# A change to a kernel

A Trainium2 kernel in Tile. Each change is traced through the code before it is run; then its result is given, and at the end why.

## The reference

~~~python
import numpy as np
def setup_inputs():
    batch, n_q_heads, n_kv_heads, seq, head_dim = (8, 8, 2, 1024, 64)
    return {'q': np.random.randn(batch, n_q_heads, seq, head_dim).astype(np.float32) * 0.1, 'k': np.random.randn(batch, n_kv_heads, seq, head_dim).astype(np.float32) * 0.1, 'v': np.random.randn(batch, n_kv_heads, seq, head_dim).astype(np.float32) * 0.1}
def reference(q: np.ndarray, k: np.ndarray, v: np.ndarray) -> np.ndarray:
    n_q_heads = q.shape[1]
    n_kv_heads = k.shape[1]
    heads_per_group = n_q_heads // n_kv_heads
    head_dim = q.shape[-1]
    scale = 1.0 / np.sqrt(head_dim)
    output = np.zeros_like(q)
    for g in range(n_kv_heads):
        q_start = g * heads_per_group
        q_end = q_start + heads_per_group
        q_group = q[:, q_start:q_end, :, :].copy()
        k_group = k[:, g:g + 1, :, :].copy()
        v_group = v[:, g:g + 1, :, :].copy()
        scores = scale * np.matmul(q_group, k_group.transpose(0, 1, 3, 2))
        scores_max = np.max(scores, axis=-1, keepdims=True)
        attn = np.exp(scores - scores_max)
        attn = attn / (np.sum(attn, axis=-1, keepdims=True) + 1e-08)
        output[:, q_start:q_end, :, :] = np.matmul(attn, v_group)
    return output.astype(np.float32)
import numpy as _np_drawn
_drawn = setup_inputs
def setup_inputs():
    _np_drawn.random.seed(158817809)
    return _drawn()
~~~

## The kernel

This version passes the check below.

~~~python
import math
from contextlib import ExitStack
import concourse.bass as bass
import concourse.tile as tile
from concourse import bass_utils, mybir
from concourse._compat import with_exitstack
from concourse.masks import make_identity
def _hi16(ap: bass.AP) -> bass.AP:
    b = ap.bitcast(mybir.dt.bfloat16)
    return b[..., 1::2]
@with_exitstack
def kernel_body(
    ctx: ExitStack,
    tc: tile.TileContext,
    q: bass.AP,
    k: bass.AP,
    v: bass.AP,
    out: bass.AP,
):
    nc = tc.nc
    FP32 = mybir.dt.float32
    BF16 = mybir.dt.bfloat16
    AF = mybir.ActivationFunctionType
    ALU = mybir.AluOpType
    B, H, S, D = q.shape
    G = k.shape[1]
    HPG = H // G
    NPAIR = H // 2
    NKC = S // 128
    NSC = S // 128
    QBS = 512
    NQB = S // QBS
    NQS = QBS // 128
    CPERW = 3
    NCELL = 2 * NQB * NKC
    scale = 1.0 / math.sqrt(D)
    const_pool = ctx.enter_context(tc.tile_pool(name="constp", bufs=1))
    qstage_pool = ctx.enter_context(tc.tile_pool(name="qstage", bufs=2 * NSC))
    kstage_pool = ctx.enter_context(tc.tile_pool(name="kstage", bufs=2 * NSC))
    vstage_pool = ctx.enter_context(tc.tile_pool(name="vstage", bufs=2 * G))
    qT_pool = ctx.enter_context(tc.tile_pool(name="qTpool", bufs=2 * NPAIR))
    kT_pool = ctx.enter_context(tc.tile_pool(name="kTpool", bufs=2))
    pT_pool = ctx.enter_context(tc.tile_pool(name="pTpool", bufs=16))
    ostage_pool = ctx.enter_context(tc.tile_pool(name="ostage", bufs=4))
    recip_pool = ctx.enter_context(tc.tile_pool(name="recip", bufs=4))
    spool = ctx.enter_context(tc.tile_pool(name="spsum", bufs=2, space=bass.MemoryType.PSUM))
    opool = ctx.enter_context(tc.tile_pool(name="opsum", bufs=1, space=bass.MemoryType.PSUM))
    tpool = ctx.enter_context(tc.tile_pool(name="tpsum", bufs=1, space=bass.MemoryType.PSUM))
    ident = const_pool.tile([128, 128], BF16)
    make_identity(nc, ident)
    def load_stage(b):
        kstage = []
        qstage = []
        for sc in range(NSC):
            ks = kstage_pool.tile([128, G, D], FP32, name="kstage")
            nc.sync.dma_start(
                out=ks,
                in_=k[b].rearrange("g (sc p) d -> sc p g d", p=128)[sc],
            )
            kstage.append(ks)
            qstage.append(qstage_pool.tile([128, H, D], FP32, name="qstage"))
        for j in range(NPAIR):
            eng = nc.gpsimd if j % 2 == 0 else nc.sync
            for sc in range(NSC):
                eng.dma_start(
                    out=qstage[sc][:, 2 * j : 2 * j + 2, :],
                    in_=q[b, j::NPAIR].rearrange(
                        "h (sc p) d -> sc p h d", p=128
                    )[sc],
                )
        vt = []
        for g in range(G):
            vs = vstage_pool.tile([128, NKC, D + 1], FP32, name="vstage")
            nc.vector.memset(vs[:, :, D], 1.0)
            nc.sync.dma_start(
                out=vs[:, :, 0:D],
                in_=v[b, g].rearrange("(c p) d -> p c d", p=128),
            )
            vt.append(vs)
        return qstage, kstage, vt
    def transpose_group(stages, lo, name_pool):
        tp = tpool.tile([128, NSC, 128], BF16, name="tpsum")
        for sc in range(NSC):
            nc.tensor.transpose(
                tp[:, sc, :], _hi16(stages[sc])[:, lo : lo + 2, :], ident
            )
        dst = name_pool.tile([128, NSC, 128], BF16, name="xT")
        nc.vector.tensor_copy(out=dst, in_=tp)
        return dst
    def prologue_transposes(qstage, kstage):
        kT = transpose_group(kstage, 0, kT_pool)
        qT = [transpose_group(qstage, 2 * j, qT_pool) for j in range(NPAIR)]
        return qT, kT
    NCELLS = B * NPAIR * NCELL
    def cell_of(gc):
        side = gc % 2
        c = (gc // 2) % NKC
        qb = (gc // (2 * NKC)) % NQB
        pair = (gc // NCELL) % NPAIR
        b = gc // (NCELL * NPAIR)
        return b, pair, side, qb, c
    def score_wave(gw, qT, kT):
        cells = list(range(gw * CPERW, min((gw + 1) * CPERW, NCELLS)))
        n = len(cells)
        sps = spool.tile([128, CPERW, QBS], FP32, name="spsum")
        with tc.high_priority(offset=1 << 20):
            for slot, gc in enumerate(cells):
                b, pair, side, qb, c = cell_of(gc)
                nc.tensor.matmul(
                    sps[:, slot, :],
                    lhsT=kT[b][side * D : (side + 1) * D, c, :],
                    rhs=qT[(b, pair)][
                        side * D : (side + 1) * D, qb * NQS : (qb + 1) * NQS, :
                    ],
                    start=True,
                    stop=True,
                )
        pt = pT_pool.tile([128, CPERW, QBS], BF16, name="pt")
        nc.scalar.activation(
            out=pt[:, 0:n, :], in_=sps[:, 0:n, :], func=AF.Exp, scale=scale
        )
        return pt
    def output_block(b, pair, side, qb, pts, vt):
        g = side
        h = pair + side * NPAIR
        ops = opool.tile([128, NQS, D + 1], FP32, name="opsum")
        base = ((b * NPAIR + pair) * NQB + qb) * NKC * 2 + side
        for qs in range(NQS):
            for c in range(NKC):
                gc = base + 2 * c
                nc.tensor.matmul(
                    ops[:, qs, :],
                    lhsT=pts[gc // CPERW][
                        :, gc % CPERW, qs * 128 : (qs + 1) * 128
                    ],
                    rhs=_hi16(vt[b][g][:, c, :]),
                    start=(c == 0),
                    stop=(c == NKC - 1),
                )
        rec = recip_pool.tile([128, NQS], FP32, name="rec")
        nc.vector.reciprocal(out=rec, in_=ops[:, :, D])
        ost = ostage_pool.tile([128, NQS, D], FP32, name="ost")
        nc.vector.tensor_tensor(
            out=ost,
            in0=ops[:, :, 0:D],
            in1=rec.unsqueeze(2).to_broadcast([128, NQS, D]),
            op=ALU.mult,
        )
        (nc.gpsimd if (qb + side) % 2 else nc.sync).dma_start(
            out=out[b, h].rearrange("(qs p) d -> p qs d", p=128)[
                :, qb * NQS : (qb + 1) * NQS, :
            ],
            in_=ost,
        )
    NGW = (NCELLS + CPERW - 1) // CPERW
    ready_after = {}
    for b in range(B):
        for pair in range(NPAIR):
            for side in range(2):
                for qb in range(NQB):
                    last = (((b * NPAIR + pair) * NQB + qb) * NKC + NKC - 1) * 2 + side
                    ready_after.setdefault(last // CPERW, []).append(
                        (b, pair, side, qb)
                    )
    staged = {0: load_stage(0)}
    qT = {}
    kT = {}
    vt = {}
    pts = {}
    done_prologue = set()
    for gw in range(NGW):
        for b0 in {cell_of(gc)[0] for gc in
                   range(gw * CPERW, min((gw + 1) * CPERW, NCELLS))}:
            if b0 in done_prologue:
                continue
            done_prologue.add(b0)
            qTb, kTb = prologue_transposes(staged[b0][0], staged[b0][1])
            for pair in range(NPAIR):
                qT[(b0, pair)] = qTb[pair]
            kT[b0] = kTb
            vt[b0] = staged[b0][2]
            if b0 + 1 < B:
                staged[b0 + 1] = load_stage(b0 + 1)
        pts[gw] = score_wave(gw, qT, kT)
        for blk in ready_after.get(gw, ()):
            output_block(*blk, pts, vt)
_INS = ['q', 'k', 'v']
_OUTS = [((8, 8, 1024, 64), 'float32')]
def kernel(**inputs):
    import numpy as _np
    import concourse.bacc as _bacc
    import concourse.tile as _tile
    from concourse import mybir as _mybir
    from concourse.bass_utils import run_bass_kernel_spmd as _run
    nc = _bacc.Bacc("TRN2", target_bir_lowering=False, num_devices=1)
    arrays, args = {}, []
    for name in _INS:
        a = _np.ascontiguousarray(inputs[name])
        if a.dtype.kind in "iu":
            a = a.astype(_np.int64)
        arrays[f"in_{name}_dram"] = a
        args.append(nc.dram_tensor(f"in_{name}_dram", a.shape, _mybir.dt.from_np(a.dtype), kind="ExternalInput").ap())
    for i, (shape, dtype) in enumerate(_OUTS):
        dt = _mybir.dt.from_np(_np.dtype(dtype))
        args.append(nc.dram_tensor(f"out_{i}_dram", shape, dt, kind="ExternalOutput").ap())
    with _tile.TileContext(nc) as tc:
        kernel_body(tc, *args)
    r = _run(nc, [arrays], core_ids=[0])
    got = tuple(r.results[0][f"out_{i}_dram"] for i in range(len(_OUTS)))
    return got[0]
~~~

## The check

Each version is built for the chip and then run in the instruction-level simulator with its race detector on. The run must end, and the outputs must be finite and agree with the reference within bounds. A version can fail by a data race, a semaphore race, a deadlock, NaN or inf, wrong values, a read of memory that it has not written, or a refusal by the build. The simulator fills memory that was never written with NaN and refuses most reads of bytes that still belong to an earlier tile. Tile gives a tile its slot at its first write; tiles of one tag take their slots in the order in which the code first writes them, while other ready work may be reordered; a deadlock over slots is found when the kernel is built. The race detector takes semaphore waits and drains, with what follows from them, as order. Queue order serves between TensorE's matmuls and transposes, except in the row-tile case below; on another engine it does not order a compute instruction's write after an earlier compute instruction's read, whatever the distance. It also counts as data races, when nothing orders them, two engines on one PSUM bank and 32-partition quadrant, reads included; two matmuls from different row tiles of one tiling mode into one bank and quadrant; and two Pool instructions in which different Q7 cores both read or both write the same 16 partitions, the cores being counted from each operand's start partition. A wait on an engine's compute instruction covers its earlier compute instructions. Most reads of SBUF or PSUM bytes last written under another tensor's name are refused, padding included.

## Change 1, to the kernel above

~~~diff
--- before.py
+++ after.py
@@ -4,10 +4,6 @@
 import concourse.tile as tile
 from concourse import bass_utils, mybir
 from concourse._compat import with_exitstack
-from concourse.masks import make_identity
-def _hi16(ap: bass.AP) -> bass.AP:
-    b = ap.bitcast(mybir.dt.bfloat16)
-    return b[..., 1::2]
 @with_exitstack
 def kernel_body(
     ctx: ExitStack,
@@ -24,166 +20,157 @@
     ALU = mybir.AluOpType
     B, H, S, D = q.shape
     G = k.shape[1]
-    HPG = H // G
-    NPAIR = H // 2
+    NPAIR = H // G
     NKC = S // 128
-    NSC = S // 128
     QBS = 512
     NQB = S // QBS
     NQS = QBS // 128
-    CPERW = 3
-    NCELL = 2 * NQB * NKC
     scale = 1.0 / math.sqrt(D)
-    const_pool = ctx.enter_context(tc.tile_pool(name="constp", bufs=1))
-    qstage_pool = ctx.enter_context(tc.tile_pool(name="qstage", bufs=2 * NSC))
-    kstage_pool = ctx.enter_context(tc.tile_pool(name="kstage", bufs=2 * NSC))
-    vstage_pool = ctx.enter_context(tc.tile_pool(name="vstage", bufs=2 * G))
+    units = [(b, j, qb) for b in range(B) for j in range(NPAIR) for qb in range(NQB)]
+    NSTEP = len(units) * NKC
+    LAG = NKC + 2
+    WIDTHS = (3, 3)
+    scr_pool = ctx.enter_context(
+        tc.tile_pool(name="scr", bufs=2, space=bass.MemoryType.DRAM)
+    )
     qT_pool = ctx.enter_context(tc.tile_pool(name="qTpool", bufs=2 * NPAIR))
     kT_pool = ctx.enter_context(tc.tile_pool(name="kTpool", bufs=2))
-    pT_pool = ctx.enter_context(tc.tile_pool(name="pTpool", bufs=16))
-    ostage_pool = ctx.enter_context(tc.tile_pool(name="ostage", bufs=4))
-    recip_pool = ctx.enter_context(tc.tile_pool(name="recip", bufs=4))
-    spool = ctx.enter_context(tc.tile_pool(name="spsum", bufs=2, space=bass.MemoryType.PSUM))
-    opool = ctx.enter_context(tc.tile_pool(name="opsum", bufs=1, space=bass.MemoryType.PSUM))
-    tpool = ctx.enter_context(tc.tile_pool(name="tpsum", bufs=1, space=bass.MemoryType.PSUM))
-    ident = const_pool.tile([128, 128], BF16)
-    make_identity(nc, ident)
-    def load_stage(b):
-        kstage = []
-        qstage = []
-        for sc in range(NSC):
-            ks = kstage_pool.tile([128, G, D], FP32, name="kstage")
-            nc.sync.dma_start(
-                out=ks,
-                in_=k[b].rearrange("g (sc p) d -> sc p g d", p=128)[sc],
+    v_pool = ctx.enter_context(tc.tile_pool(name="vpool", bufs=3 * G))
+    p_pool = ctx.enter_context(tc.tile_pool(name="ppool", bufs=12))
+    ostage_pool = ctx.enter_context(tc.tile_pool(name="ostage", bufs=3))
+    recip_pool = ctx.enter_context(tc.tile_pool(name="recip", bufs=3))
+    spools = [
+        ctx.enter_context(
+            tc.tile_pool(name=f"spsum{w}", bufs=1, space=bass.MemoryType.PSUM)
+        )
+        for w in range(len(WIDTHS))
+    ]
+    opool = ctx.enter_context(
+        tc.tile_pool(name="opsum", bufs=1, space=bass.MemoryType.PSUM)
+    )
+    qT = {}
+    kT = {}
+    vt = {}
+    def load_batch(b):
+        kscr = scr_pool.tile([S, G * D], BF16, name="kscr")
+        nc.gpsimd.dma_start(
+            out=kscr.rearrange("s (g d) -> s g d", g=G),
+            in_=k[b].rearrange("g s d -> s g d"),
+        )
+        kt = kT_pool.tile([128, S], BF16, name="kT")
+        nc.sync.dma_start_transpose(out=kt, in_=kscr)
+        kT[b] = kt
+        for j in range(NPAIR):
+            qscr = scr_pool.tile([S, G * D], BF16, name=f"qscr{j}")
+            nc.gpsimd.dma_start(
+                out=qscr.rearrange("s (g d) -> s g d", g=G),
+                in_=q[b, j::NPAIR].rearrange("g s d -> s g d"),
             )
-            kstage.append(ks)
-            qstage.append(qstage_pool.tile([128, H, D], FP32, name="qstage"))
-        for j in range(NPAIR):
-            eng = nc.gpsimd if j % 2 == 0 else nc.sync
-            for sc in range(NSC):
-                eng.dma_start(
-                    out=qstage[sc][:, 2 * j : 2 * j + 2, :],
-                    in_=q[b, j::NPAIR].rearrange(
-                        "h (sc p) d -> sc p h d", p=128
-                    )[sc],
-                )
-        vt = []
+            qt = qT_pool.tile([128, S], BF16, name="qT")
+            nc.sync.dma_start_transpose(out=qt, in_=qscr)
+            qT[(b, j)] = qt
         for g in range(G):
-            vs = vstage_pool.tile([128, NKC, D + 1], FP32, name="vstage")
-            nc.vector.memset(vs[:, :, D], 1.0)
-            nc.sync.dma_start(
+            vs = v_pool.tile([128, NKC, D + 1], BF16, name="vs")
+            nc.gpsimd.memset(vs[:, :, D], 1.0)
+            nc.gpsimd.dma_start(
                 out=vs[:, :, 0:D],
                 in_=v[b, g].rearrange("(c p) d -> p c d", p=128),
             )
-            vt.append(vs)
-        return qstage, kstage, vt
-    def transpose_group(stages, lo, name_pool):
-        tp = tpool.tile([128, NSC, 128], BF16, name="tpsum")
-        for sc in range(NSC):
-            nc.tensor.transpose(
-                tp[:, sc, :], _hi16(stages[sc])[:, lo : lo + 2, :], ident
+            vt[(b, g)] = vs
+    pcell = {}
+    ops_of = {}
+    state = {"tile": None, "cells": [], "n": 0}
+    def flush():
+        cells = state["cells"]
+        if not cells:
+            return
+        pt = p_pool.tile([128, max(WIDTHS), QBS], BF16, name="pt")
+        nc.scalar.activation(
+            out=pt[:, 0 : len(cells), :],
+            in_=state["tile"][:, 0 : len(cells), :],
+            func=AF.Exp,
+            scale=scale,
+        )
+        for slot, key in enumerate(cells):
+            pcell[key] = pt[:, slot, :]
+        state["tile"] = None
+        state["cells"] = []
+        state["n"] += 1
+    def score_step(i):
+        b, j, qb = units[i // NKC]
+        c = i % NKC
+        full = False
+        for side in range(G):
+            w = state["n"] % len(WIDTHS)
+            if state["tile"] is None:
+                state["tile"] = spools[w].tile([128, WIDTHS[w], QBS], FP32, name=f"sps{w}")
+            nc.tensor.matmul(
+                state["tile"][:, len(state["cells"]), :],
+                lhsT=kT[b][side * D : (side + 1) * D, c * 128 : (c + 1) * 128],
+                rhs=qT[(b, j)][side * D : (side + 1) * D, qb * QBS : (qb + 1) * QBS],
+                start=True,
+                stop=True,
             )
-        dst = name_pool.tile([128, NSC, 128], BF16, name="xT")
-        nc.vector.tensor_copy(out=dst, in_=tp)
-        return dst
-    def prologue_transposes(qstage, kstage):
-        kT = transpose_group(kstage, 0, kT_pool)
-        qT = [transpose_group(qstage, 2 * j, qT_pool) for j in range(NPAIR)]
-        return qT, kT
-    NCELLS = B * NPAIR * NCELL
-    def cell_of(gc):
-        side = gc % 2
-        c = (gc // 2) % NKC
-        qb = (gc // (2 * NKC)) % NQB
-        pair = (gc // NCELL) % NPAIR
-        b = gc // (NCELL * NPAIR)
-        return b, pair, side, qb, c
-    def score_wave(gw, qT, kT):
-        cells = list(range(gw * CPERW, min((gw + 1) * CPERW, NCELLS)))
-        n = len(cells)
-        sps = spool.tile([128, CPERW, QBS], FP32, name="spsum")
-        with tc.high_priority(offset=1 << 20):
-            for slot, gc in enumerate(cells):
-                b, pair, side, qb, c = cell_of(gc)
-                nc.tensor.matmul(
-                    sps[:, slot, :],
-                    lhsT=kT[b][side * D : (side + 1) * D, c, :],
-                    rhs=qT[(b, pair)][
-                        side * D : (side + 1) * D, qb * NQS : (qb + 1) * NQS, :
-                    ],
-                    start=True,
-                    stop=True,
-                )
-        pt = pT_pool.tile([128, CPERW, QBS], BF16, name="pt")
-        nc.scalar.activation(
-            out=pt[:, 0:n, :], in_=sps[:, 0:n, :], func=AF.Exp, scale=scale
+            state["cells"].append((i, side))
+            if len(state["cells"]) == WIDTHS[w]:
+                flush()
+    def output_step(i):
+        u, step = divmod(i, NKC)
+        b, j, qb = units[u]
+        half, part = divmod(step, NKC // 2)
+        if step == 0:
+            ops_of[u] = opool.tile([128, G, 512], FP32, name="ops")
+        ops = ops_of[u]
+        for c in (2 * part, 2 * part + 1):
+            for qs in range(NQS):
+                for rows in range(2):
+                    side = rows ^ half
+                    lo = rows * 64
+                    nc.tensor.matmul(
+                        ops[:, side, qs * (D + 1) : (qs + 1) * (D + 1)],
+                        lhsT=pcell[(u * NKC + c, side)][
+                            lo : lo + 64, qs * 128 : (qs + 1) * 128
+                        ],
+                        rhs=vt[(b, side)][lo : lo + 64, c, :],
+                        start=(half == 0 and c == 0 and qs == 0),
+                        stop=(half == 1 and c == NKC - 1 and qs == NQS - 1),
+                    )
+        if step < NKC - 1:
+            return
+        for c in range(NKC):
+            for side in range(G):
+                del pcell[(u * NKC + c, side)]
+        o = ops_of.pop(u)[:, :, 0 : NQS * (D + 1)].rearrange(
+            "p g (s e) -> p g s e", e=D + 1
         )
-        return pt
-    def output_block(b, pair, side, qb, pts, vt):
-        g = side
-        h = pair + side * NPAIR
-        ops = opool.tile([128, NQS, D + 1], FP32, name="opsum")
-        base = ((b * NPAIR + pair) * NQB + qb) * NKC * 2 + side
-        for qs in range(NQS):
-            for c in range(NKC):
-                gc = base + 2 * c
-                nc.tensor.matmul(
-                    ops[:, qs, :],
-                    lhsT=pts[gc // CPERW][
-                        :, gc % CPERW, qs * 128 : (qs + 1) * 128
-                    ],
-                    rhs=_hi16(vt[b][g][:, c, :]),
-                    start=(c == 0),
-                    stop=(c == NKC - 1),
-                )
-        rec = recip_pool.tile([128, NQS], FP32, name="rec")
-        nc.vector.reciprocal(out=rec, in_=ops[:, :, D])
-        ost = ostage_pool.tile([128, NQS, D], FP32, name="ost")
+        rec = recip_pool.tile([128, G, NQS], FP32, name="rec")
+        nc.vector.reciprocal(out=rec, in_=o[:, :, :, D])
+        ost = ostage_pool.tile([128, G, NQS, D], FP32, name="ost")
         nc.vector.tensor_tensor(
             out=ost,
-            in0=ops[:, :, 0:D],
-            in1=rec.unsqueeze(2).to_broadcast([128, NQS, D]),
+            in0=o[:, :, :, 0:D],
+            in1=rec.unsqueeze(3).to_broadcast([128, G, NQS, D]),
             op=ALU.mult,
         )
-        (nc.gpsimd if (qb + side) % 2 else nc.sync).dma_start(
-            out=out[b, h].rearrange("(qs p) d -> p qs d", p=128)[
-                :, qb * NQS : (qb + 1) * NQS, :
-            ],
-            in_=ost,
-        )
-    NGW = (NCELLS + CPERW - 1) // CPERW
-    ready_after = {}
-    for b in range(B):
-        for pair in range(NPAIR):
-            for side in range(2):
-                for qb in range(NQB):
-                    last = (((b * NPAIR + pair) * NQB + qb) * NKC + NKC - 1) * 2 + side
-                    ready_after.setdefault(last // CPERW, []).append(
-                        (b, pair, side, qb)
-                    )
-    staged = {0: load_stage(0)}
-    qT = {}
-    kT = {}
-    vt = {}
-    pts = {}
-    done_prologue = set()
-    for gw in range(NGW):
-        for b0 in {cell_of(gc)[0] for gc in
-                   range(gw * CPERW, min((gw + 1) * CPERW, NCELLS))}:
-            if b0 in done_prologue:
-                continue
-            done_prologue.add(b0)
-            qTb, kTb = prologue_transposes(staged[b0][0], staged[b0][1])
-            for pair in range(NPAIR):
-                qT[(b0, pair)] = qTb[pair]
-            kT[b0] = kTb
-            vt[b0] = staged[b0][2]
-            if b0 + 1 < B:
-                staged[b0 + 1] = load_stage(b0 + 1)
-        pts[gw] = score_wave(gw, qT, kT)
-        for blk in ready_after.get(gw, ()):
-            output_block(*blk, pts, vt)
+        for side in range(G):
+            nc.sync.dma_start(
+                out=out[b, j + side * NPAIR].rearrange("(s p) d -> p s d", p=128)[
+                    :, qb * NQS : (qb + 1) * NQS, :
+                ],
+                in_=ost[:, side],
+            )
+    per_batch = NPAIR * NQB * NKC
+    with tc.manual_schedule():
+        load_batch(0)
+        for i in range(NSTEP + LAG):
+            if i < NSTEP:
+                if i % per_batch == 4 and i // per_batch + 1 < B:
+                    load_batch(i // per_batch + 1)
+                score_step(i)
+                if i == NSTEP - 1:
+                    flush()
+            if i >= LAG:
+                output_step(i - LAG)
 _INS = ['q', 'k', 'v']
 _OUTS = [((8, 8, 1024, 64), 'float32')]
 def kernel(**inputs):
~~~

### Trace

1. Hunks in order.
- Imports: `make_identity` and `_hi16` go; bf16 operands now come from casting DMAs.
- Constants and pools: `NPAIR = H // G` = 4, `units` = 64, `NSTEP` = 512, `LAG` = 10, `WIDTHS = (3, 3)`. New DRAM pool `scr` (bufs 2), `vpool` (6), `ppool` (12), PSUM pools `spsum0`, `spsum1`, `opsum` (1 each). Staging pools and `tpsum` go.
- `load_batch`: k and q cast into `kscr`/`qscr{j}`, then `dma_start_transpose` into `kT`/`qT` [128, 1024]; `vs` becomes bf16 [128, 8, 65].
- `flush`, `score_step`: score cells packed three to a PSUM tile, exp into `pt`.
- `output_step`: `ops` [128, 2, 512], 64-row matmuls, new start/stop flags, one epilogue for both sides.
- Main loop under `tc.manual_schedule()`.

2. PSUM space. `sps0` and `sps1` are 3 × 2 KiB each, `ops` is 2 × 2 KiB: 3 + 3 + 2 = 8 banks, 16384 bytes of 16384. Each cell and each `ops[:, side]` is a whole bank. The 4 × 65 = 260 columns used per side fit in 512. SBUF per partition: `qT` 16 KiB, `kT` 4 KiB, `pt` 36 KiB, `vs` and `ost` about 6 KiB each, far below the limit.

3. Loads. Every casting DMA (`kscr`, `qscr`, `vs[:, :, 0:D]`) is on `nc.gpsimd`, every transpose on `nc.sync` with a 2-byte dtype and an SBUF destination. The Trainium skill, "DMA: Bandwidth & Descriptors", requires casts on GpSimd and plain transposes on SP or ACT, and warns against two transposing streams; only the SP stream exists. The k DMA moves 2048 runs of 64 elements with an outer dim of 1024. `kscr` is fully written (1024 × 128) before the transpose reads it, a tile dependency. Row `g*64 + d` of `kT` is group g; `q[b, j::4]` gives heads j and j+4, groups 0 and 1, matching `out[b, j + side * NPAIR]`. The move from PE transposes to DMA keeps the column order s, so `c * 128 : (c + 1) * 128` is key chunk c, as `(c p)` in v.

4. `vs`. `nc.gpsimd.memset(vs[:, :, D], 1.0)` writes column 64 at byte 128 + 130c, 2-byte aligned; the DMA writes columns 0..63. All 65 columns are written before `rhs=vt[...][lo : lo + 64, c, :]`. The new Pool datapath instructions are the memsets; each starts at partition 0 over 128 partitions, so the same Q7 core writes the same 16 partitions every time, and the cross-core rule is not met.

5. Are `pcell` keys present when read? Cell number n = 2i + side is flushed once tile n // 3 fills. `output_step` for unit u, step s runs at i = 8u + s + 10, after `score_step(i)`. It needs cells up to step 8u + 7 at s = 3 (i = 8u + 13), and steps 8u, 8u+1 at s = 0. A cell is flushed at most one step later. Last trip: 1024 cells = 341 × 3 + 1; cell 1023 is flushed by `if i == NSTEP - 1: flush()` with `len(cells)` = 1, reading only the written bank. Unit 63 outputs at i = 514..521, inside `range(522)`.

6. `pt` slots. Unit u's cells 16u..16u+15; half 1 rereads chunks 0,1 at s = 4 (i = 8u + 14), chunks 2,3 at s = 5, and so on. For u = 0, i = 14: cells 0..29 exist, tiles 0..9 flushed, tile 0 still live: 10. At i = 15: cells to 31, tile 9 newest, oldest tile 1. At i = 16: cells to 33, tile 10, oldest cell 8, tile 2: 9. For u = 1, i = 22: cells to 45, tiles to 14, oldest cell 16 in tile 5: 10. For u = 2, i = 30: cells to 61, tiles to 19, oldest tile 10: 10. For u = 63, i = 518: tiles 336..341. A span of 30 cells covers at most 11 tiles, under 12.

7. Batch slots. `load_batch(b+1)` is issued at i = 64b + 4. `kT` and `qT` of batch b−1 were last read by scores at i = 64b − 1, so bufs 2 and 8 suffice. `vs` of batch b−1 is read until i = 64b + 9, later than the load; three batches are live, and `bufs=3 * G` = 6 holds them. The `scr` tiles of batch b−1 are last read by the transposes of batch b−1. `ops` of unit u is released by the epilogue at i = 8u + 17, traced before the first write of unit u+1 at i = 8u + 18. No wait points forward in program order.

8. Accumulation flags. Half 0, c = 0, qs = 0: rows 0 → side 0 with `start=True`, rows 1 → side 1 with `start=True`; one start per bank, the first matmul into it. The Trainium skill, "PSUM — Partial Sum Buffer", states that such a matmul clears the bits of the whole bank on the quadrants written (all four, M = 128) and that later groups on disjoint columns overwrite where bits are clear. So qs = 1..3 at c = 0 overwrite, later ones add. Side 0 receives rows 0..63 of all 8 chunks in half 0 and rows 64..127 in half 1; side 1 the reverse. Every key is summed once. `lhsT` and `rhs` both start at `lo`, as the row tile requires. The epilogue reads columns 0..259 only, all written.

9. Row tiles sharing a bank? `side = rows ^ half`. Within half 0: bank 0 is written by row tile 0, bank 1 by row tile 64, so neighbours differ in bank. At s = 4 the roles swap: bank 1 is written by row tile 0 and bank 0 by row tile 64. Unit 0: i = 13 ends with (rows 0 → bank 0), (rows 1 → bank 1), c = 7, qs = 3; i = 14 begins its output with (rows 0 → bank 1). Both are 64-row matmuls with 128 output partitions: one tiling mode, different row tiles, same bank, columns overlapping across the half. Queue order does not serve here, and the same skill page says row tiles need software synchronization; Tile gives two TensorE instructions queue order only.

10. Does some semaphore chain close it? Between them lie the two matmuls of `score_step(14)`, cells 28 and 29 in tile 9 (`sps1`), opened at cell 27 in step 13. That slot wait was on the exp of tile 7, which waited on cell 23's matmul (step 11), covering output matmuls only up to i = 10. The `pt` tiles read at i = 14 were flushed long before. Flush 9 follows cell 29, but no PE instruction waits on it until cell 33 at i = 16. Cell 30 at i = 15 waits on exp 8, covering cell 26 of step 13, issued before `output_step(3)`. No printed line waits on the matmuls of i = 11..13 before the swapped matmuls of i = 14. The pair stays unordered.

11. Score tiles. Tile parity: `sps0` slot 0 takes cells 0, 6, 12 (always side 0), and reuse passes through the exp's read, a semaphore chain PE → ACT → PE. Each cell has its own bank. Reuse of `ops` passes likewise through the DVE epilogue.

12. Weighing. Space, slots, indices, flags and values close. The half swap in `output_step` puts two row tiles into one `ops` bank with only queue order between them, in every unit, first at i = 14. The forecast is a data race on PSUM bank `ops[:, 1]`.

Verdict before the run: it fails with a data race (chance of passing: 22 in 100).

### Result

The version failed with a data race.

~~~text
PsumBankConflict: PSUM bank conflict (core 0): PE WRITE(ops_182) and the earlier PE WRITE(ops_182) both use PSUM bank 7, partitions 0-31, and nothing orders them: the earlier instruction is PE instruction #184 and engine PE is only synchronized with PE instructions through #80. PSUM collision: two Tensor Engine matmuls from different row tiles (stationary operands at SBUF partitions 64 and 0, tiling mode 64x128) write the same PSUM bank quadrant (partitions 0-127 and 0-127) without ordering. The PE array runs different row tiles of one tiling mode concurrently; on trn2 this is NRT error 1004 (PSUM_COLLISION) at 4 or more fp32 columns per matmul and silently wrong sums at 1-2 columns.
Prior Instruction I-258 :  PE Matmult out=[dt.float32@ops_182_set+707:[[1024, 128], [1, 65]]] in=[dt.bfloat16@vs_109_set+33735:[[520, 64], [1, 65]], dt.bfloat16@pt_172_set+98688:[[1536, 64], [1, 128]]] start_tensor_calc=False stop_tensor_calc=False tile_size=(64, 128) tile_position=(64, 0) ldweights=False 
Current Instruction I-263 :  PE Matmult out=[dt.float32@ops_182_set+512:[[1024, 128], [1, 65]]] in=[dt.bfloat16@vs_109_set:[[520, 64], [1, 65]], dt.bfloat16@pt_116_set+512:[[1536, 64], [1, 128]]] start_tensor_calc=False stop_tensor_calc=False tile_size=(64, 128) tile_position=(0, 0) ldweights=False 
~~~

## Trying a fix

Steps 9 and 10 found it: I-258 (row tile 64, offset 707: side 1, `qs` 3) and I-263 (row tile 0, offset 512: side 1, `qs` 0) share bank 7; earlier instruction #184 lies beyond #80. A semaphore chain must separate the halves, in every unit, including after the last scores.

~~~diff
--- before.py
+++ after.py
@@ -119,5 +119,5 @@
         b, j, qb = units[u]
         half, part = divmod(step, NKC // 2)
-        if step == 0:
+        if part == 0:
             ops_of[u] = opool.tile([128, G, 512], FP32, name="ops")
         ops = ops_of[u]
@@ -133,21 +133,28 @@
                         ],
                         rhs=vt[(b, side)][lo : lo + 64, c, :],
-                        start=(half == 0 and c == 0 and qs == 0),
-                        stop=(half == 1 and c == NKC - 1 and qs == NQS - 1),
+                        start=(c == 0 and qs == 0),
+                        stop=(c == NKC - 1 and qs == NQS - 1),
                     )
-        if step < NKC - 1:
+        if part < NKC // 2 - 1:
+            return
+        o = ops_of.pop(u)[:, :, 0 : NQS * (D + 1)].rearrange(
+            "p g (s e) -> p g s e", e=D + 1
+        )
+        if half == 0:
+            acc = ostage_pool.tile([128, G, NQS, D + 1], FP32, name="acc")
+            nc.vector.tensor_copy(out=acc, in_=o)
+            state["acc"] = acc
             return
         for c in range(NKC):
             for side in range(G):
                 del pcell[(u * NKC + c, side)]
-        o = ops_of.pop(u)[:, :, 0 : NQS * (D + 1)].rearrange(
-            "p g (s e) -> p g s e", e=D + 1
-        )
+        tot = ostage_pool.tile([128, G, NQS, D + 1], FP32, name="tot")
+        nc.vector.tensor_tensor(out=tot, in0=state["acc"], in1=o, op=ALU.add)
         rec = recip_pool.tile([128, G, NQS], FP32, name="rec")
-        nc.vector.reciprocal(out=rec, in_=o[:, :, :, D])
+        nc.vector.reciprocal(out=rec, in_=tot[:, :, :, D])
         ost = ostage_pool.tile([128, G, NQS, D], FP32, name="ost")
         nc.vector.tensor_tensor(
             out=ost,
-            in0=o[:, :, :, 0:D],
+            in0=tot[:, :, :, 0:D],
             in1=rec.unsqueeze(3).to_broadcast([128, G, NQS, D]),
             op=ALU.mult,
~~~

Each half now has its own `ops` tile and closed groups. The single slot of `opool` makes half 1 wait for the vector copy, which waits for half 0's matmuls; that chain also holds for the last units. The sum takes one PSUM input. PSUM stays at eight banks; `acc` and `tot` add about 12 KiB per partition. Slots are freed in program order. The remaining risk is a second fault that the stop at unit 0 hid. Chance of passing: 85 in 100.

The patched version passed the check.

The run confirms that the wait between the halves is enough for the check, in unit 63 too; the patched version was not run on a chip. The patch cures the fault: half 1 waits for the vector copy of half 0, and the 64-row matmuls stay. It gives up accumulating both halves in PSUM and letting half 1 follow half 0 at once, and adds a copy and an add per unit.

## Why change 1 failed

The rule comes from the check and from the Trainium skill, "PSUM — Partial Sum Buffer": matmuls from different row tiles of one tiling mode may not write one bank and 32-partition quadrant at the same time, and software must synchronize them. Disjoint columns do not help. The kernel before the change contracted over 128 rows here.

A chip is exposed: that page reports error 1004 at four or more columns, and these write 65. Two score matmuls separate the reported pair, but in unit 63 (i = 517, 518) none do.

The trace in hindsight. Steps 9 and 10 decided the case. Step 9 named the swap at i = 14, and step 10 placed the last synchronized matmul at cell 23: with two PE instructions per matmul, that 40th matmul fits the message's #80. The reported pair writes columns 195..259 and 0..64 of its bank, which are disjoint, so step 9's "columns overlapping across the half" was not needed. Steps 5 to 7 and 10 took program order under `tc.manual_schedule()` as given; the instruction counts fit it. In the patched version step 8's flags and step 7's release of `ops` apply per half.

To carry over. Where a change splits matmuls into row tiles, list for each PSUM bank and 32-partition quadrant the order of row tiles that write it. At every change of row tile within one tiling mode, find an order by semaphore waits or drains after the last matmul that the other row tile wrote there, since queue order and disjoint columns do not serve.
